# A change to a kernel

A Trainium2 kernel in raw Bass. Each change is traced through the code before it is run; then its result is given, and at the end why.

## The inputs

From the reference program:

~~~python
D_MODEL = 1024
BATCH = 1
SEQ = 256
DEPTH = 2
GRID_W = 64
CTX_LEN = 256
D_MIX = D_MODEL
CONF_W = D_MIX // 4
SCONV_W = D_MIX // 4
LRU_W = D_MIX // 2
MIX_HEAD_DIM = 64
MIX_HEADS = D_MIX // MIX_HEAD_DIM
CONF_K = 31
SCONV_K = 3
LRU_CONV_K = 4
CONF_PAD = ((CONF_K - 1) // 2, (CONF_K - 1) // 2)
SCONV_PAD = ((SCONV_K - 1) // 2, (SCONV_K - 1) // 2)
LRU_PAD = (LRU_CONV_K // 2, LRU_CONV_K - 1 - LRU_CONV_K // 2)
LRU_HEAD_DIM = 64
LRU_HEADS = LRU_W // LRU_HEAD_DIM
LRU_C = 8.0
D_FF = ((8 * D_MODEL // 3 + 127) // 128) * 128
N_EXPERTS = 8
TOP_K = 2
N_DENSE = (DEPTH + 1) // 2
N_MOE = DEPTH // 2
EPS = 1e-6
SPLITS = (CONF_W, 2 * CONF_W, 2 * CONF_W + SCONV_W, 2 * CONF_W + 2 * SCONV_W,
          2 * CONF_W + 3 * SCONV_W, 2 * CONF_W + 3 * SCONV_W + LRU_W)
W_IN_COLS = 2 * CONF_W + 3 * SCONV_W + 2 * LRU_W
C_X_START = SPLITS[4]
C_X_END = SPLITS[5]
kernel_name = 'hybrid_conformer_shortconv_rglru_moe_dit'
~~~

The reference program's inputs, by name, type and shape:

~~~text
x: float32 [1, 256, 1024]
c: float32 [1, 1024]
ctx: float32 [1, 256, 1024]
c_ctx: float32 [1024]
w_mod: float32 [2, 1024, 6144]
b_mod: float32 [2, 6144]
g_norm1: float32 [2, 1024]
g_norm2: float32 [2, 1024]
w_in: float32 [2, 1024, 2304]
conf_w: float32 [2, 31, 256]
conf_b: float32 [2, 256]
conf_ln_g: float32 [2, 256]
conf_ln_b: float32 [2, 256]
sconv_w: float32 [2, 3, 256]
lru_conv_w: float32 [2, 4, 512]
lru_conv_b: float32 [2, 512]
lru_wa: float32 [2, 2, 8, 64, 64]
lru_ba: float32 [2, 2, 512]
lru_wx: float32 [2, 2, 8, 64, 64]
lru_bx: float32 [2, 2, 512]
lru_lam: float32 [2, 2, 512]
g_mix: float32 [2, 1024]
w_out: float32 [2, 1024, 1024]
ffn_w1: float32 [1, 1024, 2816]
ffn_w3: float32 [1, 1024, 2816]
ffn_w2: float32 [1, 2816, 1024]
router_w: float32 [1, 1024, 8]
router_b: float32 [1, 8]
moe_w1: float32 [1, 8, 1024, 2816]
moe_w3: float32 [1, 8, 1024, 2816]
moe_w2: float32 [1, 8, 2816, 1024]
g_final: float32 [1024]
~~~

## The kernel

This version passes the check below. Parts that the changes do not touch are left out, as marked.

~~~python
import concourse.bass as bass
from concourse import mybir
from contextlib import ExitStack
F32 = mybir.dt.float32
F32R = mybir.dt.float32r
I32 = mybir.dt.int32
U32 = mybir.dt.uint32
ALU = mybir.AluOpType
ACT = mybir.ActivationFunctionType
AXX = mybir.AxisListType.X
P = 128
D = 1024
KD = D // P
NC = 256
NX = 256
T = NC + NX
GRID = 64
ROWS = NX // GRID
DFF = 2816
KF = DFF // P
KG = KF // 2
NE = 8
CAP = 128
MORE = 3
NT = 4
NS = NE - NT
TURNS = NE + MORE + 1
SCAP = 64
S_DONE_AT = {0: 3, 1: 11, 2: 18}
S_SILU_AT = {0: 4, 1: 12, 2: 19}
S_W3_AT = {0: 7, 1: 15, 2: 21}
S_HID_AT = {0: 8, 1: 16, 2: 22}
S_TURN_AT = {0: 13, 1: 21, 2: 27}
MORE_AT = (10, 13, 16)
S_SEL_AT, S_PICK_AT = 6, 16
HEADS = D // 64
EPS = 1e-6
CONF_K, SCONV_K, LRU_K = 31, 3, 4
CONF_PAD = CONF_K // 2
CW = 2048
RAW = 5
SPL = 3
WIN_ORDER = [0, 1, 4, 3, 2, 5, 6, 7, 8]
NWIN, NWOUT = 9, 4
UP, DOWN = 2 * KF // 2, KF // 2
PER_EXPERT = UP + DOWN
GROUPS = 4
MOD_W = 32
MOD_K = 4
START_MODS = [(0, 0), (0, 1)]
QUARTERS = 4
EARLY = 2
MIX_MODS = {0: ([(0, 2), (0, 3)], [(0, 4), (0, 5)]), 1: ([(1, 2), (1, 3)], [(1, 4), (1, 5)])}
NORM_MODS = [(1, 0), (1, 1)]
RING = 3
E_SLOT = [j % RING for j in range(PER_EXPERT)]
AHEAD = 3
UPC = [(m, 2 * q, 2, 1024 * g, 1024) for g in range(2) for m in range(2) for q in range(4)]
UPC += [c for m in range(2) for c in ((m, 0, 4, 2048, 512), (m, 4, 4, 2048, 512), (m, 0, 8, 2560, 256))]
assert len(UPC) == UP
PARTS = 6
W1_FIRST, W3_FIRST = (0, 8, 16), (4, 12, 19)
SILU_AT = {0: 3, 1: 3, 2: 11, 3: 11, 4: 18, 5: 19}
HID_AT = {0: 7, 1: 7, 2: 15, 3: 15, 4: 20, 5: 21}
TURN_AT = {0: 9, 1: 11, 2: 17, 3: 19, 4: 23, 5: 25}
SEL_AT, PICK_AT = 5, 14
GATHER_AT = {23: (0, 1, 2), 26: (3, 4, 5), 29: (6, 7)}
GATHER_BANK = (0, 1, 5)
XCAP = 32
XGROUP = P // XCAP
X_DONE_AT = {0: 3, 1: 11, 2: 18}
X_W3_AT = {0: 7, 1: 15, 2: 21}
X_SILU_AT = {0: 2, 1: 9, 2: 16}
X_BEHIND = {j: (j + AHEAD,) if j + AHEAD < PER_EXPERT else () for j in range(PER_EXPERT)}
X_BEHIND.update({0: (), 1: (3,), 2: (4, 5)})
# ... lines 76 to 81 stand in the diff
def parts_at(where, j):
    return [p for p in where if where[p] == j]
def x_place(kt):
    if kt < 16:
        return 2 * (kt // 8) + kt % 2, kt % 8 // 2
    return (4, kt - 16) if kt < 20 else (5, kt - 20)
COL = {}
def table(parts):
    row, out = 0, []
    for name, rows in parts:
        COL[name] = row
        out.append((name, row, rows))
        row += rows
    return out, row
TABLES, COLS = [], 0
for _n, _parts in enumerate([
    [("c", 8), ("c_ctx", 8), ("g_norm1", 16), ("b_mod", 96)],
    [("g_norm2", 16), ("g_final", 8), ("g_mix", 16), ("sconv_w", 12), ("lru_conv_w", 32)],
    [("conf_b", 4), ("conf_ln_g", 4), ("conf_ln_b", 4), ("lru_conv_b", 8), ("lru_ba", 16), ("lru_bx", 16),
     ("lru_lam", 16)],
    [("conf_w", 124)],
]):
    _t, _rows = table(_parts)
    for _name, _row, _k in _t:
        COL[_name] = COLS + _row
    TABLES.append((_t, _rows, COLS))
    COLS += _rows
def s_place(kt):
    if kt < 16:
        return 4 * (kt // 8) + kt % 4, kt % 8 // 4
    return (8 + kt % 2, (kt - 16) // 2) if kt < 20 else (10, kt - 20)
class Count:
    def __init__(self, marks):
        self.n, self.marks, self.again = 0, marks, False
    def __call__(self, *name):
        self.n += 1
        if name and not self.again:
            assert name not in self.marks
            self.marks[name] = self.n
        return 1
SPLIT = [("w_in", 0, c) for c in WIN_ORDER] + [("w_out", 0, c) for c in range(NWOUT)]
for _g in range(2):
    SPLIT += [("up", _g, i) for i in range(KG)] + [("down", _g, d) for d in range(KD)]
SPLIT += [("w_in", 1, c) for c in WIN_ORDER] + [("w_out", 1, c) for c in range(NWOUT)]
ORD = {c: n for n, c in enumerate(SPLIT)}
NORM_SPLIT = {(0, 2): ORD[("w_out", 0, NWOUT - 1)], (1, 1): ORD[("down", 1, KD - 1)]}
LATE_SPLIT = set(NORM_SPLIT.values())
def mods_after(c):
    if c[0] == "w_in" and c[2] == WIN_ORDER[-1]:
        return [(l, q, kq) for batch in MIX_MODS[c[1]] for l, q in batch for kq in range(MOD_K)]
    if c == ("w_out", 0, NWOUT - 1):
        return [(l, q, kq) for l, q in NORM_MODS for kq in range(MOD_K)]
    return []
def schedule():
    chunks = []
    for c4 in range(QUARTERS):
        chunks += [("quarter", q, c4) for _, q in START_MODS]
        if c4 == 0:
            chunks += SPLIT[:EARLY]
    chunks += SPLIT[EARLY:SPL]
    for n, c in enumerate(SPLIT):
        chunks += SPLIT[n + SPL:n + SPL + 1]
        chunks += [("mod",) + m for m in mods_after(c)]
    return chunks
CHUNKS = schedule()
GATES_BEFORE = SPLIT[4]
POS = {c: n for n, c in enumerate(CHUNKS)}
def width(c):
    return KG * P if c[0] == "down" else CW
def program(nc, a, out, known, marks):
    def at(*name):
        return known[name] if known else 1
    ctx = ExitStack()
    with ctx:
        def sem(name):
            return ctx.enter_context(nc.semaphore(name))
        cursor = [-(-nc.sbuf_base // 64) * 64]
        def sb(name, shape, dt=F32):
            size = 4
            for s in shape[1:]:
# ... lines 162 to 237 left out
        top = sb("top", [P, 2, 8])
# ... lines 239 to 271 left out
        before = sb("before", [P, P])
# ... lines 273 to 308 left out
        s_dve, s_act, s_pe = sem("s_dve"), sem("s_act"), sem("s_pe")
# ... lines 310 to 316 left out
        for j in range(PER_EXPERT):
# ... lines 318 to 379 left out
                return act_done, at("evac", ORD[c])
            if c[0] == "w_in":
                return dve_done, at("evac", ORD[c])
            if c[0] == "w_out":
                return dve_done, at("xT", "w_out", c[1], 2 * c[2] + 1)
            if c[0] == "up":
                return dve_done, at("hid", c[1], c[2])
            return dve_done, at("xT", "down", c[1], c[2])
        def s_raw(j):
            return raw_x[:, :] if j % RING == RING - 1 else raw[:, RING + j % RING, :]
        def hds(u, n=1):
            if n == 1:
                return xT[:, u // 2, P * (u % 2):P * (u % 2) + P]
            return xT[:, u // 2:(u + n) // 2, 0:NC]
        def selTs(g=None):
            return xT[:, KD - 2 + g, 0:NC] if g is not None else xT[:, KD - 2:KD, 0:NC]
        def y_low(i8, l, ts, dve, V):
            dve.wait_ge(act_done, at("y_hi", l, i8))
            V.scalar_tensor_tensor(h_lo[:, i8, ts], y[:, i8, ts], colv("g_mix", 8 * l + i8),
                                   h_hi[:, i8, ts].bitcast(F32), ALU.mult, ALU.subtract)\
                .then_inc(dve_done, dve_n("y_lo", l, i8))
        block = ctx.enter_context(nc.Block())
        @block.sync
        def _(sp):
            def load(c):
                n = POS[c]
                slot = raw[:, n % RAW, :]
                if n >= RAW:
                    sp.wait_ge(free_sem(CHUNKS[n - RAW]), at(*free_name(CHUNKS[n - RAW])))
                if c[0] == "up":
                    dst = slot.rearrange("p (k w c) -> p k w c", k=KD, w=2)
                    f = P * (KG * c[1] + c[2])
                    for w, name in enumerate(("ffn_w1", "ffn_w3")):
                        src = a[name][0].rearrange("(k p) c -> p k c", p=P)[:, :, f:f + P]
                        sp.dma_start(dst[:, :, w, :], src).then_inc(raw_in[n % RAW], 16)
                else:
                    k = {"mod": 2, "down": KG}.get(c[0], KD)
                    dst = slot[:, 0:width(c)].rearrange("p (k c) -> p k c", k=k)
                    sp.dma_start(dst, weights(c)).then_inc(raw_in[n % RAW], 16)
            def gate_weights(l):
                for w, name in enumerate(("lru_wa", "lru_wx")):
                    for d in range(2):
                        src = a[name][l, d].rearrange("(t u) i j -> u i t j", u=2)
                        for u in range(2):
                            half = slice(64 * u, 64 * u + 64)
                            sp.dma_start(G[half, 8 * d + 4 * w:8 * d + 4 * w + 4, half], src[u])\
                              .then_inc(gate_in, 16)
            for s, name in enumerate(("ctx", "x")):
                sp.dma_start(x_in[:, s, :].rearrange("p (t c) -> p t c", t=2),
                             a[name][0].rearrange("(t p) c -> p t c", p=P)).then_inc(tokens_in[s], 16)
            for c in CHUNKS:
                if c == GATES_BEFORE:
                    sp.wait_ge(pool_done, at("G_zero"))
                    gate_weights(0)
                if c == ("up", 0, 5):
                    sp.wait_ge(pe_done, at("gate", 0, 7))
                    gate_weights(1)
                load(c)
            def expert_chunk(e, j, slot, landed):
                if j < UP:
                    m, k0, nk, c0, nc_ = UPC[j]
                    src = a[("moe_w1", "moe_w3")[m]][0].rearrange("e (k p) c -> (e k) p c", p=P)
                    src = src[bass.ds(e * KD + k0, nk), :, c0:c0 + nc_]
                    sp.dma_start(slot.rearrange("p (k c) -> p k c", k=nk), src.rearrange("k p c -> p k c"))\
                      .then_inc(landed[E_SLOT[j]], 16)
                else:
                    src = a["moe_w2"][0].rearrange("e (k p) c -> (e k) p c", p=P)
                    src = src[bass.ds(e * KF + 2 * (j - UP), 2), :, :]
                    sp.dma_start(slot.rearrange("p (k c) -> p k c", k=2), src.rearrange("k p c -> p k c"))\
                      .then_inc(landed[E_SLOT[j]], 16)
            K = at("per_expert", "dve")
            last = {E_SLOT[j]: j for j in range(PER_EXPERT)}
            def taken(j, shift):
                if j < PER_EXPERT:
                    sp.wait_ge(dve_done, (at("first_lo", j) if shift is None else at("e_lo", j) + shift) if j >= SPL or
                               shift is None else at("next_lo", j) - K + shift)
                else:
                    sp.wait_ge(dve_done, at("next_lo", j - PER_EXPERT) + shift)
            def t_chunk(e, j):
                expert_chunk(e, j, raw[:, E_SLOT[j], :], exp_in)
# ... lines 460 to 475 stand in the diff
                sp.wait_ge(free_sem(c), at(*free_name(c)))
            sp.wait_ge(pe_done, at("mm", ORD[("w_out", 1, NWOUT - 1)]))
            sp.wait_ge(pool_done, at("rw_zero"))
            sp.dma_start(rw[:, :, 0:NE], a["router_w"][0].rearrange("(k p) e -> p k e", p=P)).then_inc(rout_in, 16)
            sp.dma_start(rb[0:NE, :], a["router_b"].rearrange("o e -> e o")).then_inc(rout_in, 16)
            sp.wait_ge(dve_done, at("order"))
            Ks = at("per_s", "pe")
            e = expert_of(0)
            for j in range(RING):
                t_chunk(e, j)
            sp.wait_ge(dve_done, at("order_s"))
            e_s = expert_of(NE)
            for j in range(RING):
                s_chunk(e_s, j)
            for j in range(AHEAD):
                taken(j, None)
                sp.wait_ge(x_pe, at("x_mm", j))
                t_chunk(e, j + RING)
            pair(e, e_s, expert_of(1), expert_of(NE + 1), 0, top=True)
            with sp.Fori(1, NT - 1, 1) as n:
                pair(expert_of(n), expert_of(n + NE), expert_of(n + 1), expert_of(n + NE + 1), n)
            sp.wait_ge(x_dve, at("again"))
            pair(expert_of(NT - 1), expert_of(TURNS - 1), None, None, NT - 1, last=True)
            sp.wait_ge(s_pe, at("s_mm", PER_EXPERT - 1) + (NT - 1) * Ks)
            sp.dma_start(gain, a["g_final"].rearrange("(o c) -> o c", o=1).to_broadcast([P, D])).then_inc(gain_in, 16)
            with sp.Fori(0, MORE, 1) as r:
                e = expert_of(NT + r)
                left = sp.value_load(again_i[0:1, 0, bass.ds(r, 1)], min_val=0, max_val=NE)
                with sp.If(left > 0):
                    for j in range(PER_EXPERT):
                        if j < RING:
                            sp.wait_ge(dve_done, at("e_lo", PER_EXPERT - RING + j) - K + (NT + r) * K)
                        elif j < RING + SPL:
                            sp.wait_ge(m_dve, r * SPL + (j - RING + 1))
                        else:
                            sp.wait_ge(dve_done, at("e_lo", j - RING) + (NT + r) * K)
                        t_chunk(e, j)
                sp.nop()
            for t in range(2):
                sp.wait_ge(fin_dve, at("fin_out", t))
                sp.dma_start(out[0][P * t:P * t + P, :], fo[:, t, :]).then_inc(stored, 16)
            sp.wait_ge(stored, 32)
        @block.gpsimd
        def _(pool):
            def own():
                if pool_n.n:
                    pool.wait_ge(pool_done, pool_n.n)
            for m, v in ((ident, 0.0), (ones_d, 1.0 / D), (eps, EPS)):
                own()
                nc.gpsimd.memset(m[:, :], v).then_inc(pool_done, pool_n())
            own()
            nc.gpsimd.affine_select(out=ident[:, :], in_=ident[:, :], compare_op=ALU.not_equal, fill=1.0, base=0,
                                    pattern=[[-1, P]], channel_multiplier=1).then_inc(pool_done, pool_n("ident"))
            own()
            nc.gpsimd.memset(cc[:, :, :], 0.0).then_inc(pool_done, pool_n("cc_zero"))
            for g in range(GROUPS):
                nc.gpsimd.tensor_copy(fold[:, 2 * g:2 * g + 2], ident[:, MOD_W * g:MOD_W * g + 2])\
                    .then_inc(pool_done, pool_n(*(("fold",) if g == GROUPS - 1 else ())))
            own()
            nc.gpsimd.tensor_copy(fold_q[:, :], fold[:, 0:2]).then_inc(pool_done, pool_n())
            for g in range(1, GROUPS):
                own()
                nc.gpsimd.tensor_tensor(fold_q[:, :], fold_q[:, :], fold[:, 2 * g:2 * g + 2], ALU.add)\
                    .then_inc(pool_done, pool_n(*(("fold_q",) if g == GROUPS - 1 else ())))
            own()
            nc.gpsimd.memset(head_1[:, :], 0.0).then_inc(pool_done, pool_n())
            for h in range(2):
                own()
                nc.gpsimd.memset(head_1[64 * h:64 * h + 64, HEADS - 2 + h:HEADS - 1 + h], 1.0 / 64)\
                    .then_inc(pool_done, pool_n())
            own()
            nc.gpsimd.memset(G[:, :, :], 0.0).then_inc(pool_done, pool_n("G_zero"))
            for l in range(2):
                if l == 1:
                    pool.wait_ge(pe_done, at("mm", ORD[("down", 1, KD - 1)]))
                own()
                nc.gpsimd.memset(vp[:, :, :, :], 0.0).then_inc(pool_done, pool_n())
                own()
                nc.gpsimd.memset(sp_[:, :, :], 0.0).then_inc(pool_done, pool_n())
                own()
# ... lines 556 to 616 left out
        def _(pe):
            def mm(dst, lhsT, rhs, first, last):
                return nc.tensor.matmul(dst, lhsT, rhs, start=first, stop=last)
            def split_mm(dst, w, x, first, last):
                mm(dst, w[0], x[0], first, False)
# ... lines 622 to 971 left out
            def x_mm(j):
                slot = raw[:, E_SLOT[j], :]
                pe.wait_ge(exp_in[E_SLOT[j]], e_arrived[j])
                if j < UP:
                    m, k0, nk, c0, nc_ = UPC[j]
                    bw = 256 if nc_ == 1024 else P
                    col = P if nc_ == 256 else 0
                    if j in W1_FIRST[1:]:
                        pe.wait_ge(x_dve, at("x_hid", W1_FIRST.index(j) - 1))
                    if j in W3_FIRST:
                        pe.wait_ge(x_act, at("x_silu", W3_FIRST.index(j)))
                    for kk in range(nk):
                        for g in range(nc_ // bw):
                            o = nc_ * kk + bw * g
                            c = 256 * m + col
                            i = mm(bank[X_BANK][XCAP * g:XCAP * g + XCAP, c:c + bw], hcx[:, k0 + kk, :],
                                   slot[:, o:o + bw], k0 + kk == 0, k0 + kk == KD - 1)
                else:
                    if j == UP:
                        pe.wait_ge(x_dve, at("x_hid", 2))
                    for kk in range(2):
                        k = 2 * (j - UP) + kk
                        u, place = x_place(k)
                        pe.wait_ge(x_act, at("x_hd", u // 2))
                        for g in range(XGROUP):
                            o = D * kk + 256 * g
                            i = mm(bank[X_BANK][XCAP * g:XCAP * g + XCAP, 0:256], hdx[:, u, XCAP * place:XCAP * place + XCAP],
                                   slot[:, o:o + 256], k == 0, k == KF - 1)
                i.then_inc(x_pe, xpe_n("x_mm", j))
            def turn_bank_free(j, de, ae, sd, sa, top, s):
                users = [(SEL_AT, "sel", 0)] + [(at_, "t", p) for p, at_ in TURN_AT.items()]
                users += [(S_SEL_AT, "s_sel", 0)] * s + [(at_, "s", g) for g, at_ in S_TURN_AT.items() if s]
                users += [(X_SEL_AT, "x_sel", 0)] * top + [(at_, "x", n) for n, at_ in X_TURN_AT.items() if top]
# ... lines 1005 to 1013 left out
                elif kind == "s":
                    pe.wait_ge(s_act, at("s_hd", n) + sa)
# ... lines 1016 to 1035 left out
            def s_mm(j, n, first):
                sd, sa = n * Ksd, n * Ksa
                slot = s_raw(j)
                if j == 0 and not first:
                    pe.wait_ge(s_act, at("s_y") - Ksa + sa)
                if j in W1_FIRST[1:]:
                    pe.wait_ge(s_act, at("s_silu", W1_FIRST.index(j) - 1) + sa)
                if j in W3_FIRST[1:]:
                    pe.wait_ge(s_dve, at("s_hid", W3_FIRST.index(j) - 1) + sd)
                if j == W3_FIRST[0]:
                    pe.wait_ge(dve_done, at("e_add", 1) + n * Kd)
                if j == UP:
                    pe.wait_ge(s_act, at("s_silu", 2) + sa)
                pe.wait_ge(s_in[j % RING], e_arrived[j] + n * e_level[j % RING])
                if j < UP:
                    m, k0, nk, c0, nc_ = UPC[j]
                    bw, col = nc_ // 2, 256 if nc_ == 256 else 0
                    for kk in range(nk):
                        for g in range(2):
                            o = nc_ * kk + bw * g
                            i = mm(bank[4 + m][SCAP * g:SCAP * g + SCAP, col:col + bw], hcs[:, k0 + kk, :],
                                   slot[:, o:o + bw], k0 + kk == 0, k0 + kk == KD - 1)
                else:
                    for kk in range(2):
                        k = 2 * (j - UP) + kk
                        u, place = s_place(k)
                        pe.wait_ge(s_act, at("s_hd", k // 8) + sa)
                        for g in range(2):
                            o = D * kk + 512 * g
                            i = mm(bank[4][SCAP * g:SCAP * g + SCAP, :], hds(u)[:, SCAP * place:SCAP * place + SCAP],
                                   slot[:, o:o + 512], k == 0, k == KF - 1)
                i.then_inc(s_pe, spe_n("s_mm", j))
            def expert(turn_no, top=False, s=True):
                de, ae = turn_no * Kd, turn_no * Ka
                sd, sa = (turn_no * Ksd, turn_no * Ksa) if s else (0, 0)
                first, second = top, isinstance(turn_no, int) and turn_no == 1
                def turn(p):
                    pe.wait_ge(dve_done, at("e_hid", p) + de)
                    for t in range(part_cols(p) // P):
                        i = nc.tensor.transpose(bank[TURN_BANK][:, P * t:P * t + P],
                                                hid[:, p % 2, P * t:P * t + P], ident[:, :])
                    i.then_inc(pe_done, pe_n("e_turn", p))
                def up(j):
                    m, k0, nk, c0, nc_ = UPC[j]
                    sl = j % SPL
                    if j in W1_FIRST[1:]:
                        pe.wait_ge(act_done, at("e_silu", 2 * W1_FIRST.index(j) - 1) + ae)
                    if j == W3_FIRST[0]:
                        pe.wait_ge(dve_done, at("e_add", KD - 1) + de)
                    elif j in W3_FIRST:
                        pe.wait_ge(dve_done, at("e_hid", 2 * W3_FIRST.index(j) - 1) + de)
                    if j < SPL and not s:
                        pe.wait_ge(m_dve, (turn_no - NT) * SPL + (j + 1))
                    elif j < SPL:
                        pe.wait_ge(dve_done, at("first_lo", j) if first else at("next_lo", j) - Kd + de)
                    else:
                        pe.wait_ge(dve_done, at("e_lo", j) + de)
                    for kk in range(nk):
                        for o in range(0, nc_, 512):
                            n = min(512, nc_ - o)
                            at_ = nc_ * kk + o
                            i = split_mm(bank[2 * m + (c0 + o) // 512 % 2][:, 0:n],
                                         (hc_hi[:, k0 + kk, :], hc_lo[:, k0 + kk, :]),
                                         (w_hi[:, sl, at_:at_ + n], w_lo[:, sl, at_:at_ + n]),
                                         k0 + kk == 0, k0 + kk == KD - 1)
                            if first and j == 1 and kk == 0:
                                i.then_inc(pe_done, pe_n("e_back", o // 512))
                    i.then_inc(pe_done, pe_n("e_mm", j))
                def down(j):
                    sl = j % SPL
                    if j == UP:
                        pe.wait_ge(dve_done, at("e_hid", PARTS - 1) + de)
                    pe.wait_ge(dve_done, at("e_lo", j) + de)
                    if (j - UP) % 2 == 0:
                        pe.wait_ge(dve_done, at("e_hd", (j - UP) // 2) + de)
                    for kk in range(2):
                        k = 2 * (j - UP) + kk
                        for half in range(2):
                            cols = slice(D * kk + 512 * half, D * kk + 512 * half + 512)
                            i = split_mm(bank[2 + half][:, :], (hd_hi[:, k, :], hd_lo[:, k, :]),
                                         (w_hi[:, sl, cols], w_lo[:, sl, cols]), k == 0, k == KF - 1)
                    i.then_inc(pe_done, pe_n("e_mm", j))
                if not first:
                    pe.wait_ge(act_done, at("next_hc", 7) - Ka + ae)
                    if s:
                        pe.wait_ge(s_dve, at("s_hc") - Ksd + sd)
                for j in range(PER_EXPERT):
                    if j < UP:
# ... lines 1124 to 1133 stand in the diff
                        pe.wait_ge(dve_done, at("e_y", 1) - Kd + de)
                        for odd in range(2):
                            back(range(odd, KD, 2), pe_done, pe_n, ("e_back", odd), x=second, s=s)
                    if j == SEL_AT:
                        pe.wait_ge(dve_done, at("e_add", 3) + de)
                        turned_sel(sel, cw1, pe_done, pe_n, "e_turned")
                    if s and j == S_SEL_AT:
                        turn_bank_free(j, de, ae, sd, sa, top, s)
                        turned_sel(sel_s, cw1_s, s_pe, spe_n, "s_turned")
                    if top and j == X_SEL_AT:
                        turn_bank_free(j, de, ae, sd, sa, top, s)
                        turned_sel(sel_x, cw1, x_pe, xpe_n, "x_turned")
                    for p in parts_at(TURN_AT, j):
                        turn_bank_free(j, de, ae, sd, sa, top, s)
                        turn(p)
                    for g in parts_at(S_TURN_AT, j) if s else ():
                        turn_bank_free(j, de, ae, sd, sa, top, s)
                        s_turn(g, sd)
                    for n in parts_at(X_TURN_AT, j) if top else ():
                        turn_bank_free(j, de, ae, sd, sa, top, s)
                        x_turn(n)
                    for n in GATHER_AT.get(j, ()):
                        if n == 0:
                            pe.wait_ge(dve_done, at("next_sel") + de)
                            if s:
                                pe.wait_ge(s_dve, at("s_sel") + sd)
                                pe.wait_ge(s_dve, at("s_hid", 2) + sd)
                        if n >= 3:
                            pe.wait_ge(act_done, at("next_hc", n - 3) + ae)
                            if s:
                                pe.wait_ge(s_dve, at("s_part", n - 3) + sd)
                        gather(n, s)
                if not s:
                    pe.wait_ge(dve_done, at("e_y", 1) + de)
                    pe.wait_ge(act_done, at("next_hc", 7) + ae)
            pe.wait_ge(dve_done, at("first_sel"))
            pe.wait_ge(x_dve, at("x_sel"))
            pe.wait_ge(s_dve, at("s_first_sel"))
            pe.wait_ge(act_done, at("ht_hi", 1, 1))
            first_gather(0, 4)
            pe.wait_ge(dve_done, at("ht_lo"))
            first_gather(1, 0)
            Ksd, Ksa = at("per_s", "dve"), at("per_s", "act")
            pe.wait_ge(x_dve, at("x_hc"))
            for j in range(AHEAD):
                x_mm(j)
            pe.wait_ge(act_done, at("first_hc", 1, 3))
            pe.wait_ge(s_dve, at("s_first_hc"))
            n0, ns0 = pe_n.n, spe_n.n
            expert(0, top=True)
            marks[("per_expert", "pe")] = pe_n.n - n0
            marks[("per_s", "pe")] = spe_n.n - ns0
            pe_n.n, pe_n.again = n0, True
            spe_n.again = True
            expert(1)
            with pe.Fori(2, NT, 1) as e:
                expert(e)
            pe.wait_ge(s_dve, at("s_hc") + (NS - 1) * Ksd)
            pe.wait_ge(x_dve, at("again"))
            with pe.Fori(0, MORE, 1) as r:
                left = pe.value_load(again_i[0:1, 0, bass.ds(r, 1)], min_val=0, max_val=NE)
                with pe.If(left > 0):
                    expert(r + NT, s=False)
                pe.nop()
            pe.wait_ge(dve_done, at("e_y", 1) + (NT - 1) * Kd)
            pe.wait_ge(act_done, at("next_hc", 7) + (NT - 1) * Ka)
            for d in (0, 1, 2, 3, 5, 6, 7, 4):
                if d == 4:
                    pe.wait_ge(s_act, at("s_y") + (NS - 1) * Ksa)
                for n, y_part in enumerate((y_hi, y_lo)):
                    mm(bank[d][:, 0:NX], y_part[:, P * d:P * d + P], selT[:, :], n == 0, False)
            for d in range(KD):
                mm(bank[d][:, 0:NX], y_s[:, P * (d % 4):P * (d % 4) + P], selTs(d // 4), False, True)\
                    .then_inc(fin_pe, fpe_n("last_back", d))
            for half in range(2):
                pe.wait_ge(fin_dve, at("last_add", 4 * half + 3))
                for t in range(2):
                    for d in range(4 * half, 4 * half + 4):
                        i = nc.tensor.transpose(bank[2 * half + t][:, P * (d % 4):P * (d % 4) + P],
                                                xT[:, d, NC + P * t:NC + P * t + P], ident[:, :])
                    i.then_inc(fin_pe, fpe_n("fin_turn", t, half))
        @block.scalar
        def _(act):
            def hi(s):
# ... lines 1218 to 1466 left out
            def e_hi(j, shift, level, name):
                act.wait_ge(exp_in[E_SLOT[j]], e_arrived[j] + level)
                if name != "first_hi":
                    act.wait_ge(pe_done, at("e_mm", (j - SPL) % PER_EXPERT) + shift)
                nc.scalar.activation(w_hi[:, j % SPL, :], raw[:, E_SLOT[j], :], ACT.Copy)\
                    .then_inc(act_done, act_n(name, j))
            def x_step(j):
                for n in parts_at(X_SILU_AT, j):
                    if n:
                        act.wait_ge(x_dve, at("x_hid", n - 1))
                    act.wait_ge(x_pe, at("x_mm", X_DONE_AT[n]))
# ... lines 1478 to 1483 left out
                if j == X_Y_AT:
                    act.wait_ge(x_dve, at("x_slot_w"))
                    act.wait_ge(x_pe, at("x_mm", PER_EXPERT - 1))
                    nc.scalar.activation(y_x[:, :], bank[X_BANK][:, 0:256], ACT.Copy, scale=slot_wx[:, :])\
                        .then_inc(x_act, xact_n("x_y"))
            def s_step(j, n):
                sp_, sd = n * at("per_s", "pe"), n * at("per_s", "dve")
                for g in parts_at(S_SILU_AT, j):
                    w = 512 if g < 2 else 384
                    act.wait_ge(s_pe, at("s_mm", S_DONE_AT[g]) + sp_)
                    if g:
                        act.wait_ge(s_dve, at("s_hid", g - 1) + sd)
                    nc.scalar.activation(gs_s[:, 0:w], bank[4][:, 0:w], ACT.Silu).then_inc(s_act, sact_n("s_silu", g))
                for g in parts_at(S_TURN_AT, j - 1):
                    act.wait_ge(s_pe, at("s_turn", g) + sp_)
                    if g < 2:
                        nc.scalar.activation(hds(4 * g, 4), bank[TURN_BANK][:, :].rearrange("p (d c) -> p d c", d=2),
                                             ACT.Copy).then_inc(s_act, sact_n("s_hd", g))
                    else:
                        nc.scalar.activation(hds(8, 2), bank[TURN_BANK][:, 0:256].rearrange("p (d c) -> p d c", d=1),
                                             ACT.Copy).then_inc(s_act, sact_n())
                        nc.scalar.activation(hds(10), bank[TURN_BANK][:, 256:384], ACT.Copy)\
                            .then_inc(s_act, sact_n("s_hd", g))
                if j == PER_EXPERT - 1:
                    act.wait_ge(s_pe, at("s_mm", j) + sp_)
                    act.wait_ge(s_dve, at("s_slot_w") + sd)
                    nc.scalar.activation(y_s[:, :], bank[4][:, :], ACT.Copy, scale=slot_ws[:, :])\
                        .then_inc(s_act, sact_n("s_y"))
            def expert(turn_no, top=False, s=True, last=False):
                pp, de = turn_no * Kp, turn_no * Kd
                if not s:
                    for j in range(SPL):
                        act.wait_ge(exp_in[E_SLOT[j]], e_arrived[j] + turn_no * e_level[E_SLOT[j]])
                        act.wait_ge(pe_done, at("e_mm", PER_EXPERT - SPL + j) - Kp + pp)
                        nc.scalar.activation(w_hi[:, j, :], raw[:, E_SLOT[j], :], ACT.Copy).then_inc(m_act, 1)
                act.wait_ge(act_done, at("table") - Ka + turn_no * Ka)
# ... lines 1520 to 1526 left out
                for j in range(PER_EXPERT):
                    n = j + SPL
                    act.wait_ge(pe_done, at("e_mm", j) + pp)
                    if j == PER_EXPERT - 1:
# ... lines 1531 to 1534 left out
                    if n < PER_EXPERT:
                        e_hi(n, pp, turn_no * e_level[E_SLOT[n]], "e_hi")
                    elif s and not last:
                        n -= PER_EXPERT
                        e_hi(n, pp, (turn_no + 1) * e_level[E_SLOT[n]], "next_hi")
                    else:
                        nc.scalar.activation(nil_a[:, j - PER_EXPERT + SPL:j - PER_EXPERT + SPL + 1], eps[:, :], ACT.Copy)\
                            .then_inc(act_done, act_n("next_hi", n - PER_EXPERT))
# ... lines 1543 to 1553 left out
                    if top:
# ... lines 1555 to 1560 left out
                    if s:
                        s_step(j, turn_no)
# ... lines 1563 to 1576 left out
            expert(0, top=True)
# ... lines 1578 to 1602 left out
        def _(dve):
# ... lines 1604 to 1658 left out
            def quarter_modulated(c4):
                dve.wait_ge(pe_done, at("quarter_col", c4))
                two = slice(2 * c4, 2 * c4 + 2)
# ... lines 1662 to 1667 left out
                V.scalar_tensor_tensor(amp[:, 0, 0, two, :], modT[:, 0, 8 + 2 * c4:8 + 2 * c4 + 2, :], 1.0,
# ... lines 1669 to 1988 left out
            for t in range(2):
                V.max(top[:, t, :], lg[:, t, :]).then_inc(dve_done, dve_n())
            own()
            for t in range(2):
                V.max_index(topi[:, t, :], top[:, t, :], lg[:, t, :]).then_inc(dve_done, dve_n())
            V.tensor_tensor(pr[:, :, 0], top[:, :, 1], top[:, :, 0], ALU.subtract).then_inc(dve_done, dve_n("gap"))
# ... lines 1995 to 2050 left out
            def x_step(j):
# ... lines 2052 to 2057 left out
                for n in parts_at(X_HID_AT, j):
                    dve.wait_ge(x_act, at("x_silu", n))
                    dve.wait_ge(x_pe, at("x_mm", X_W3_AT[n]))
# ... lines 2061 to 2064 left out
            def s_step(j, n):
# ... lines 2066 to 2072 left out
                for g in parts_at(S_HID_AT, j):
                    w = 512 if g < 2 else 384
                    dve.wait_ge(s_act, at("s_silu", g) + sa)
                    dve.wait_ge(s_pe, at("s_mm", S_W3_AT[g]) + sp_)
# ... lines 2077 to 2118 left out
            def expert(turn_no, top=False, s=True, last=False):
                pp, ae, de = turn_no * Kp, turn_no * Ka, turn_no * Kd
                if not s:
                    for j in range(SPL):
                        dve.wait_ge(m_act, (turn_no - NT) * SPL + (j + 1))
# ... lines 2124 to 2132 left out
                for j in range(PER_EXPERT):
                    n = j + SPL
                    dve.wait_ge(pe_done, at("e_mm", j) + pp)
                    if j == PER_EXPERT - 1:
# ... lines 2137 to 2142 left out
                    if 1 <= j <= KD // 2:
                        for d in ((2 * j + 2) % KD, (2 * j + 3) % KD):
                            if top:
# ... lines 2146 to 2160 left out
                    if top:
                        x_step(j)
                    if s:
                        s_step(j, turn_no)
                    for p in parts_at(TURN_AT, j - 2):
                        hd_low(p)
                    if n < PER_EXPERT:
                        e_low(n, ae, "e_hi", "e_lo")
                    elif s and not last:
                        e_low(n - PER_EXPERT, ae, "next_hi", "next_lo")
                    else:
                        V.memset(nil[:, n - PER_EXPERT:n - PER_EXPERT + 1], 0.0)\
                            .then_inc(dve_done, dve_n("next_lo", n - PER_EXPERT))
                    for n in GATHER_AT.get(j - 1, ()) if s else ():
# ... lines 2175 to 2179 left out
                        else:
                            dve.wait_ge(s_dve, at("s_part", n - 4) + turn_no * at("per_s", "dve"))
                            i = V.tensor_tensor(dst, src, dst, ALU.add)
                        i.then_inc(s_dve, sdve_n(*(("s_part", n) if n < 7 else ("s_hc",))))
                    if top and j in MORE_AT:
                        (full_experts, more_turns, more_columns)[MORE_AT.index(j)]()
                    if j == PICK_AT:
                        pick(turn_no + 1, "next_sel", de)
# ... lines 2188 to 2255 left out
            expert(0, top=True)
# ... lines 2257 to 2313 left out
~~~

## The check

Each version is built for the chip and then run in the instruction-level simulator with its race detector on. The run must end, and the outputs must be finite and agree with the reference within bounds. A version can fail by a data race, a semaphore race, a deadlock, NaN or inf, wrong values, a read of memory that it has not written, or a refusal by the build. The simulator fills memory that was never written with NaN and refuses most reads of bytes that still belong to an earlier tile.

## Change 1, to the kernel above

~~~diff
--- before.py
+++ after.py
@@ -76,6 +76,10 @@
 X_HID_AT = {0: 5, 1: 13, 2: 19}
 X_TURN_AT = {0: 7, 1: 15, 2: 22}
 X_SEL_AT, X_Y_AT = 8, 30
+def narrow_behind(j, two):
+    if not two or j % 2 == 0 and j == PER_EXPERT - 1:
+        return (j,)
+    return (j - 1, j) if j % 2 else ()
 X_BANK, TURN_BANK = 7, 6
 def part_cols(p):
     return 512 if p < PARTS - 1 else 256
@@ -460,16 +464,25 @@
             def s_chunk(e, j):
                 expert_chunk(e, j, s_raw(j), s_in)
             def pair(e, e_s, after, after_s, n, top=False, last=False):
-                for j in range(PER_EXPERT):
+                def narrow(j):
                     if not last or j + RING < PER_EXPERT:
                         sp.wait_ge(s_pe, at("s_mm", j) + n * Ks)
                         s_chunk(e_s if j + RING < PER_EXPERT else after_s, (j + RING) % PER_EXPERT)
+                def wide(j):
                     t = j + RING + AHEAD
                     if not last or t < PER_EXPERT:
                         taken(j + AHEAD, n * K)
                         if top and j + AHEAD < PER_EXPERT:
                             sp.wait_ge(x_pe, at("x_mm", j + AHEAD))
                         t_chunk(e if t < PER_EXPERT else after, t % PER_EXPERT)
+                for j in range(PER_EXPERT):
+                    behind = narrow_behind(j, True)
+                    if not top:
+                        wide(j)
+                    for i in behind:
+                        narrow(i)
+                    for i in behind if top else ():
+                        wide(i)
             def expert_of(turn):
                 return sp.value_load(order_i[0:1, bass.ds(turn, 1)], min_val=0, max_val=NE - 1)
             for c in CHUNKS[-RAW:]:
@@ -1124,10 +1137,11 @@
                         up(j)
                     else:
                         down(j)
-                    if s:
-                        s_mm(j, turn_no, first)
-                    for x in X_BEHIND[j] if top else ():
-                        x_mm(x)
+                    for i in narrow_behind(j, True) if s else ():
+                        s_mm(i, turn_no, first)
+                    for i in narrow_behind(j, True) if top else ():
+                        for x in X_BEHIND[i]:
+                            x_mm(x)
                     if j == 0 and not first:
                         if second:
                             pe.wait_ge(x_act, at("x_y"))
~~~

### Trace

1. Hunks in the diff's order.
 - Hunk 1 adds `narrow_behind(j, two)`. With PER_EXPERT = 22 + 11 = 33, it gives `()` for even j below 32, `(j-1, j)` for odd j and `(32,)` for j = 32.
 - Hunk 2 regroups the sync engine's `pair`: `narrow` (the narrow weight ring, `s_in`, `s_pe`) and `wide` (ring `raw`, `exp_in`, `dve_done`, `x_pe`).
 - Hunk 3 moves TensorE's `s_mm` (banks 4 and 5, `s_pe`) and, in the top turn, `x_mm` (bank 7, `x_pe`) behind odd steps. The `if j == 0 and not first:` block after them stays put.

2. Is every chunk still covered once? Steps 1, 3, …, 31 give the pairs (0,1), (2,3), …, (30,31), and step 32 gives 32. That is 33 calls in ascending order. The `s_mm` marks and the per-turn `s_pe` count are unchanged. `two` is always True, and the helper is defined at module level.

3. Can the sync engine and TensorE block each other in a non-top turn? The issue order is wide 0, wide 1, narrow 0, narrow 1, wide 2, wide 3, narrow 2, narrow 3.
 - `wide(j)` waits for `e_lo` j+3, which VectorE makes at step j after `e_mm` j.
 - At odd J TensorE runs `up(J)`, `s_mm(J-1)`, `s_mm(J)`. The last needs narrow chunk J, loaded by `narrow(J-3)`, which is issued behind `wide(J-2)`. That needs `e_mm` J-2, already issued, and `s_mm(J-3)`, issued at step J-2.
 - At J = 3, chunk 2 is preloaded and chunk 3 comes from `narrow(0)`, after `s_mm(0)` at step 1. At J = 19, chunk 18 comes from `narrow(15)` and chunk 19 from `narrow(16)`.
 - Step 32 ends with `wide(32)`, `narrow(32)`.
 No cycle appears in the printed waits.

4. Do ScalarE or VectorE wait for a narrow result that now comes too late?
 - `S_DONE_AT` 3, 11, 18 are read at ScalarE steps 4, 12, 19. `s_mm(18)` is now issued behind `up(19)`. ScalarE step 19 waits for `e_mm` 19 anyway, and `up(19)` asks for `e_hid` 3 (step 15) and `e_lo` 19 (step 16).
 - `S_W3_AT` 7, 15, 21 are odd, so they are issued in their own step.
 - `s_mm(8)`, now at step 9, waits for `s_silu` 0 (step 4); `s_mm(12)`, at 13, for `s_hid` 0 (step 8); `s_mm(22)`, at 23, for `s_silu` 2 (step 19).
 - `s_mm(26)`, at 27, needs `s_hd` 1, turned at 21. `s_mm(30)`, at 31, needs `s_hd` 2, turned at 27.
 - `s_mm(32)` is at 32, where `s_y` waits for it.
 None of these waits points forward.

5. Does the top turn hang?
 - The sync engine issues narrow 0, narrow 1, wide 0, wide 1. `wide(0)` needs `e_lo` 3 and `x_mm` 3. The latter comes at step 1 through `X_BEHIND[1]`.
 - At step 3 TensorE issues `x_mm` 4, 5, 6. Chunk 6 comes from `wide(0)`.
 - At step 5 it issues 7 and 8. Chunk 8 comes from `wide(2)`, behind `s_mm` 2 and 3. `x_mm(8)` waits for `x_hid` 0 at VectorE step 5, which asks for `x_mm` 7, issued just before.
 - At step 9, `x_mm` 11 precedes 12. The latter waits for `x_silu` 1 at ScalarE step 9, which needs 11.
 - At step 19, `x_mm` 21 precedes 22, which waits for `x_hid` 2.
 - `x_mm` 32 is issued at 29, and `x_y` is at 30.
 The printed order holds. The left-out lines of VectorE's steps cannot be checked.

6. Bank 5 is shared between the narrow W3 product, the gather and, it seems, `back`. `s_mm(4)` still carries `pe.wait_ge(dve_done, at("e_add", 1) + n * Kd)`, now at step 5. The gather at 23 waits for `s_hid` 2. `s_mm` 22 and later write only bank 4. Moving these later loses nothing.

7. Which waits moved along with `s_mm(0)`? It holds `if j == 0 and not first:` `pe.wait_ge(s_act, at("s_y") - Ksa + sa)`. That is TensorE's wait for the previous turn's ScalarE write `nc.scalar.activation(y_s[:, :], bank[4][:, :], ACT.Copy, scale=slot_ws[:, :])`. Before the change, step 0 ran `up(0)`, `s_mm(0)`, then `back(range(odd, KD, 2), …, x=second, s=s)`. Now step 0 has an empty tuple, so it runs `up(0)` and then `back`. The `s_y` wait comes only at step 1, behind `up(1)`.

8. Does `back` with `s` read `y_s`? Its body is left out. The closing code shows the same product: `y_hi`/`y_lo` with `selT`, then `mm(bank[d][:, 0:NX], y_s[...], selTs(d // 4), …)`. With per-turn `y_s` overwritten and s=s passed, turn n's `back` must add turn n-1's narrow result, so it reads `y_s`.

9. Does another printed wait cover `s_y` before turn 1's `back`? TensorE's waits from the end of turn 0 are these.
 - `next_hc` 7 and `s_hc` come from the gathers of step 29, before step 32.
 - `up(0)` waits for `next_lo` 0, VectorE step 30.
 - `x_y` is ScalarE step 30. `s_y` is at step 32, on `s_act`.
 - `e_y` 1 on `dve_done` follows `e_mm` 32 in the j == 32 block of VectorE. Nothing printed makes VectorE wait for `s_y`, and ScalarE places `s_y` in `s_step`, after its own j == 32 block and `e_hi`.
 So none implies that `s_y` has completed. TensorE's issue order cannot help: the writer is another engine, and the Trainium skill's architecture page says engines run in parallel and meet only through semaphores.

10. Could `back` carry its own wait? That line is not shown. The call site puts the matching wait for the other narrow path outside it, `if second: pe.wait_ge(x_act, at("x_y"))`, and the `e_y` wait too, while the `s_y` wait sat in `s_mm(0)` immediately ahead. The printed structure therefore has `back` leaning on that wait.

11. What follows in turn 1? TensorE reads `y_s` while ScalarE's `s_y`, which itself waits for `s_mm(32)` and `s_slot_w`, may still be writing it. The read and write are unordered in turns 1, 2 and 3. Stale or unwritten `y_s` would be a consequence, but the missing order is there on every schedule. Turn 0 is spared, since `first` skips the block, and the closing `last_back` has its own `s_y` wait at d == 4.

12. Weighing: ring refills, the deadlock order and the bank reuse all close. The open fault is TensorE's read of `y_s` in `back` at step 0 of turn 1, ahead of the only printed `s_y` wait. The forecast is a data race on `y_s` between ScalarE and TensorE; the remaining doubt is the unseen body of `back`.

Verdict before the run: it fails with a data race (chance of passing: 14 in 100).

### Result

The version failed with a data race.

~~~text
RaceCondition: Single-core race (core 0)
READ(y_s_156) without proper synchronization with prior op WRITE(y_s_156) which is Activation instruction #485, but this READ is only synchronized with Activation instructions through #483.
Prior Instruction I-11440 : ACT Activation wait:S[s_dve]>=13 out=[dt.float32@y_s_156_set:[[512, 128], [1, 512]]] in=[dt.float32@bank4_set:[[512, 128], [1, 512]], 0, dt.float32@slot_ws_140_set:[[1, 128], [1, 1]], 0] func=ActivationFunctionType.Copy  update:S[s_act]++1
Current Instruction I-7708 :  PE Matmult out=[dt.float32@bank5_set:[[512, 128], [1, 256]]] in=[dt.float32@xT_65_set+3072:[[4096, 128], [1, 256]], dt.float32@y_s_156_set:[[512, 128], [1, 128]]] start_tensor_calc=False stop_tensor_calc=True tile_size=(128, 128) tile_position=(0, 0) 
~~~

## Trying a fix

Steps 7 to 9 found it. The prior instruction, I-11440, is ScalarE's `s_y` write, Activation #485; TensorE's I-7708, the `y_s` product of `back` into bank 5, is synchronized only through #483. The wait must again precede `back`, at its call site under `if s:`.

~~~diff
--- before.py
+++ after.py
@@ -1147,4 +1147,6 @@
                             pe.wait_ge(x_act, at("x_y"))
                         pe.wait_ge(dve_done, at("e_y", 1) - Kd + de)
+                        if s:
+                            pe.wait_ge(s_act, at("s_y") - Ksa + sa)
                         for odd in range(2):
                             back(range(odd, KD, 2), pe_done, pe_n, ("e_back", odd), x=second, s=s)
~~~

The added wait uses the same semaphore and count that stood ahead of `back` before the change, so `y_s` is complete when TensorE reads it. `s_y` needs the previous turn's `s_mm` 32 and `s_slot_w`, both independent of this turn's `back`, so no cycle arises. The wait left in `s_mm(0)` is redundant but harmless, and turns without `s` are unchanged. A second fault could hide in the left-out bank and turn helpers, yet the printed regrouped waits close. Chance of passing: 88 in 100.

The patched version passed the check.

The pass confirms that the restored wait orders `back` after the previous turn's `s_y`; the patched version was not run on a chip. The patch cures the fault and keeps the whole regrouping, giving up only a start of `back` before `s_y`, which the kernel before the change did not have either. The closing `d == 4` wait needs no mending. That the left-out helpers are sound rests on this one run.

## Why change 1 failed

The rule comes from the message and the Trainium skill's architecture page: engines meet only through semaphores, so a read of another engine's result needs ahead of it, in the reader's own stream, a wait that implies that the write has completed. The kernel before the change had that wait inside `s_mm(0)`, which ran in step 0 ahead of `back`. A chip could be harmed too, since nothing there holds `back` until `s_y` completes, and it could use an old or half-written `y_s`.

The trace in hindsight. The forecast was right, by the true cause. Step 7 decided it, noticing that the wait travelled with `s_mm(0)` while `back` stayed; step 9 ruled out the other printed waits.

Step 12 is false where it says "the only printed `s_y` wait": two are printed, the second at `d == 4` in the closing loop, as step 11 itself says.

Step 2 is false where it says that the `s_mm` marks are unchanged. A mark is a count in issue order, and `turned_sel(sel_s, cw1_s, s_pe, spe_n, "s_turned")` at step 6 now comes ahead of `s_mm(6)`, which moved to step 7, so that their counts on `s_pe` shift. This does no harm in itself, since the printed waits take their counts through `at(...)`.

Steps 8 and 10 inferred the unprinted body of `back`; the message settles that it reads `y_s` and that no unseen wait covers it. Step 9's place for `e_y` rests on left-out VectorE lines. The printed waits in steps 3 to 5 recount correctly, and the patched version ran to its end.

To carry over. When a call is moved to a later step, list the waits inside it and check whether the code left in the old place, here `back` reading `y_s`, relied on one of them.
